# Two-layer network with recurrent, convolutional, windowed-attention and latent-attention branches

A Trainium2 kernel in Tile, and a series of changes to it. Each change is traced through the code, then its result is given.

The kernel runs `NL = 2` layers over 768 columns, 256 of context and 512 of input, held as eight feature tiles. Dense products run on PE as three passes over high and low float32r parts, and queued generators in `self.flow` feed these passes between the steps of the recurrent branch. That branch handles four head pairs: `rwkv_prep` builds the scaled keys, `rwkv_gram` and `chunk_front` prepare the chunks, `rwkv_chunk` carries the state, and `rwkv_post` normalises the result and stores it in DRAM. Within this part PE keeps the written order through `tc.manual_schedule`, while Tile draws the semaphores and hands each tag's slots on as earlier tiles lose their last reader. The window, latent-attention and `merge` stages then read the spilled tensors back.

## The inputs

The reference program's inputs, by name, type and shape:

~~~text
x: float32 [1, 512, 1024]
c: float32 [1, 1024]
ctx: float32 [1, 256, 1024]
c_ctx: float32 [1024]
norm_w: float32 [2, 1024]
ada_w: float32 [2, 1024, 3072]
ada_b: float32 [2, 3072]
w_in: float32 [2, 1024, 10016]
rwkv_mu: float32 [2, 1664]
rwkv_w0: float32 [2, 2, 512]
rwkv_w_up: float32 [2, 2, 64, 512]
rwkv_a0: float32 [2, 2, 512]
rwkv_a_up: float32 [2, 2, 64, 512]
rwkv_k_k: float32 [2, 512]
rwkv_k_a: float32 [2, 512]
rwkv_r_k: float32 [2, 8, 64]
rwkv_gn_w: float32 [2, 512]
rwkv_gn_b: float32 [2, 512]
conv_w: float32 [2, 31, 512]
conv_b: float32 [2, 512]
conv_ln_w: float32 [2, 512]
conv_ln_b: float32 [2, 512]
attn_sink: float32 [2, 8]
mla_q_norm: float32 [2, 256]
mla_q_up: float32 [2, 256, 768]
mla_kv_norm: float32 [2, 128]
mla_kv_up: float32 [2, 128, 1024]
w_branch: float32 [2, 4, 512, 1024]
w_out: float32 [2, 1024, 1024]
final_norm_w: float32 [1024]
~~~

## The kernel

This version passes the check below. Parts that the changes do not touch are left out, as marked.

~~~python
import math
from contextlib import ExitStack
from itertools import chain
import numpy as np
import concourse.bass as bass
import concourse.tile as tile
from concourse import mybir
F32 = mybir.dt.float32
F32R = mybir.dt.float32r
BF16 = mybir.dt.bfloat16
AF = mybir.ActivationFunctionType
ALU = mybir.AluOpType
AX = mybir.AxisListType
PSUM = bass.MemoryType.PSUM
DRAM = bass.MemoryType.DRAM
D = 1024
KT = 8
TC, TX = 256, 512
TT_ = TC + TX
NL = 2
SEG_C, SEG_X = (0, TC), (TC, TT_)
C0 = math.exp(-0.5)
NCH = TT_ // 64
NCC = TC // 64
GT, GC, NG = 256, 4, 3
HALVES = [32 * h + 16 * m + j for m in range(2) for h in range(2) for j in range(16)]
TILES = {}
def _tile_columns():
    cols = []
    def add(name, lst):
        TILES[name] = len(cols)
        cols.append(list(lst) + [-1] * (128 - len(lst)))
# ... lines 33 to 64 left out
def branch_rows(b, i):
    if b == 2:
        return list(range(64 * i, 64 * i + 64)) + list(range(64 * (4 + i), 64 * (4 + i) + 64))
    return list(range(128 * i, 128 * i + 128))
COLS = _tile_columns()
NT = len(COLS)
PAR = {}
# ... lines 72 to 79 left out
NPAR = _par_layout()
CST = {}
def _constants():
# ... lines 83 to 85 left out
    def add(name, a):
        nonlocal off
        CST[name] = (off, a.shape[1])
        parts.append(a.astype(f))
        off += a.shape[1]
# ... lines 91 to 94 left out
    add("mask", np.tile(np.concatenate([strict, incl], 1), (2, 1)))
    add("blk", np.kron(np.eye(2), np.ones((64, 64))))
    add("ones", np.ones((128, 128)))
    add("scan", np.tile((np.arange(GT) % 64 != 0).astype(f)[None], (128, 1)))
    add("sel", (np.arange(128)[:, None] % 32 == np.arange(2)[None, :]).astype(f))
    return np.concatenate(parts, 1)
CONST = _constants()
NCONST = CONST.shape[1]
def _rope_tables():
# ... lines 104 to 122 left out
    return np.concatenate([np.tile(c, (2, 1)), np.tile(s, (2, 1)), m, lo, hi], 1).astype(f)
ROPE = _rope_tables()
def pack(inp):
    f = np.float32
    A = {k: np.asarray(v) for k, v in inp.items()}
# ... lines 128 to 144 left out
    out["w_up"] = np.tile(up.reshape(NL, 4, 64, 512), (1, 1, 2, 1))
# ... lines 146 to 151 left out
    def put(name, a):
        o, n = PAR[name]
        par[:, :, o:o + n] = a.reshape(NL, n, 128).transpose(0, 2, 1)
# ... lines 155 to 168 left out
    return {k: np.ascontiguousarray(v) for k, v in out.items()}
def drain(steps):
    while True:
        try:
            next(steps)
        except StopIteration as e:
            return e.value
class Net:
    def __init__(self, es, tc, a, out, taps=None):
# ... lines 178 to 181 left out
        self.cp = es.enter_context(tc.tile_pool(name="const", bufs=1))
        self.hp = es.enter_context(tc.tile_pool(name="hx", bufs=KT))
        self.wp = es.enter_context(tc.tile_pool(name="w", bufs=2))
        self.ps = es.enter_context(tc.tile_pool(name="ps", bufs=1, space=PSUM))
        self.dr = es.enter_context(tc.tile_pool(name="dr", bufs=1, space=DRAM))
        self.cst = self.cp.tile([128, NCONST], F32, name="cst")
        nc.sync.dma_start(self.cst, a["cst"])
    def n(self, s):
        self.uid += 1
        return f"{s}_{self.uid}"
    def c(self, name):
        o, n = CST[name]
        return self.cst[:, o:o + n]
    def pm(self, name, i=0, n=1):
        o, _ = PAR[name]
        return self.par[:, o + i:o + i + n]
    def pd(self, n=512):
        return self.ps.tile([128, n], F32, tag="d", name=self.n("d"), bufs=2)
    def pD(self, n):
        return self.psum("D", [128, 512], 4)[:, :n]
    def psum(self, tag, shape, bufs):
        return self.pp.tile(shape, F32, tag=tag, name=self.n(tag), bufs=bufs)
    def pA(self, shape):
        return self.psum("A", shape, 3)
    def pB(self, shape):
        return self.psum("B", shape, 1)
    def pE(self, shape):
        return self.psum("E", shape, 1)
    def pS(self):
        return self.psum("S", [128, 1024], 2)
    def pT(self, shape):
        return self.psum("T", shape, 1)
    def tap(self, name, ap):
        if name in self.taps:
            self.nc.sync.dma_start(self.taps[name], ap)
    def split_w(self, src, n=1024, pool=None, bufs=3, raws=None):
# ... lines 218 to 220 left out
        for o in range(0, n, 512):
            raw = (raws or self.wp).tile([128, 512], F32, tag="raw", name=self.n("raw"), bufs=3)
            hi = pool.tile([128, 512], F32R, tag="wh", name=self.n("wh"), bufs=bufs)
            lo = pool.tile([128, 512], F32R, tag="wl", name=self.n("wl"), bufs=bufs)
# ... lines 225 to 229 left out
        return out
    def passes(self, ps, wh, wl, xh, xl, first, last):
        mm = self.nc.tensor.matmul
        n = xh.shape[-1]
        yield n
        mm(ps, lhsT=wh, rhs=xh, start=first, stop=False)
        yield n
        mm(ps, lhsT=wh, rhs=xl, start=False, stop=False)
        yield n
        mm(ps, lhsT=wl, rhs=xh, start=False, stop=last)
    def mm3(self, *args):
        drain(self.passes(*args))
# ... lines 242 to 252 left out
    def dense(self, *args):
        return drain(self.dense_steps(*args))
    def proj_steps(self, l, name, segs):
        if (name, segs) in self.begun:
            return self.begun.pop((name, segs))
        return (yield from self.dense_steps(self.split_w(self.a["w_in"][l, TILES[name]]), self.hx, segs))
    def proj(self, *args):
        return drain(self.proj_steps(*args))
    def pull(self, columns):
        self.debt += columns
        while self.debt > 0 and self.flow:
            n = next(self.flow[0], None)
            if n is None:
                self.flow.pop(0)
            else:
                self.debt -= n
                self.left -= n
        if not self.flow:
            self.debt = 0
    def queue(self, steps, columns, at=None):
        self.flow.insert(len(self.flow) if at is None else at, steps)
        self.left += columns
    def finish(self, steps):
        while any(x is steps for x in self.flow):
            self.pull(512)
# ... lines 278 to 286 left out
    def silu_c(self, xp):
        nc, cp = self.nc, self.cp
        cT = xp.tile([128, 16], F32, name="cT")
        nc.sync.dma_start(cT, self.a["cT"])
        th = xp.tile([128, 16], F32, name="cth")
        nc.scalar.activation(th, cT, AF.Tanh, scale=0.5)
        nc.vector.tensor_scalar(out=th, in0=th, scalar1=0.5, scalar2=0.5, op0=ALU.mult, op1=ALU.add)
        self.sc = cp.tile([128, KT, 32], F32, name="silc")
# ... lines 295 to 297 left out
    def ada(self, pool, bufs, psum, l, fts, mod, par):
        nc = self.nc
        m = min(2, len(fts))
        for g in range(0, len(fts), m):
            bank = psum([128, 130 * m])
            ps, pm = bank[:, :128 * m], bank[:, 128 * m:]
            for x, ft in enumerate(fts[g:g + m]):
                for h in range(2):
                    raw = pool.tile([128, 512], F32, tag="araw", name=self.n("ada"), bufs=bufs)
# ... lines 307 to 310 left out
            s = pool.tile([128, 128 * m], F32, tag="adas", name=self.n("adas"), bufs=min(bufs, 2))
# ... lines 312 to 318 left out
    def ada_later(self, pool, mods):
# ... lines 320 to 322 left out
        def load(i):
            raws.append(pool.tile([128, 512], F32, tag="araw", name=self.n("ada"), bufs=ARAW))
            nc.sync.dma_start(raws[-1], self.a["ada_slim"][i])
# ... lines 326 to 328 left out
        for g in range(0, len(fts), 2):
            s = pool.tile([128, 256], F32, tag="adas", name=self.n("adas"), bufs=1)
# ... lines 331 to 349 left out
    def layer_params(self, l):
        nc, cp = self.nc, self.cp
        par = cp.tile([128, NPAR], F32, tag="par", name=f"par{l}", bufs=2)
        nc.sync.dma_start(par, self.a["par"][l])
        mod = cp.tile([128, 24, 2], F32, tag="mod", name=f"mod{l}", bufs=2)
        return par, mod
    def derived(self):
        nc = self.nc
        d = self.cp.tile([128, 64], F32, tag="dpar", name=self.n("dpar"), bufs=1)
        self.dp = {}
        off = 0
        for name, src, m, b in (("mu1", "mu", -1.0, 1.0), ("muh", "mu", 0.5, 0.0), ("w0h", "w0", 0.5, 0.0),
# ... lines 362 to 367 left out
            off += n
    def rstd(self, out, ps, scale, eps):
        nc = self.nc
        nc.vector.tensor_scalar(out=out, in0=ps, scalar1=scale, scalar2=eps, op0=ALU.mult, op1=ALU.add)
        nc.scalar.activation(out, out, AF.Sqrt)
        for i in range(0, out.shape[-1], 128):
            nc.vector.reciprocal(out[:, i:i + 128], out[:, i:i + 128])
    def norm_mod(self, pool, j, xt, sums):
        nc = self.nc
        if j == 0:
            self.modA = self.cp.tile([128, KT, 2], F32, tag="modA", name=self.n("modA"), bufs=1)
            self.hx = [(self.hp.tile([128, TT_], F32R, tag="hxh", name=self.n("hxh")),
                        self.hp.tile([128, TT_], F32R, tag="hxl", name=self.n("hxl"))) for k in range(KT)]
        A = self.modA
        s0, s1 = (SEG_C, SEG_X)[j]
        n = s1 - s0
        rs = pool.tile([128, n], F32, tag=f"rs{j}", name=self.n("rs"), bufs=1)
        self.rstd(rs, sums, 1.0 / D, 1e-6)
        for k in range(KT):
# ... lines 387 to 392 left out
            t = pool.tile([128, n], F32, tag=f"hxt{j}", name=self.n("hxt"), bufs=3)
# ... lines 394 to 398 left out
    def shift_mix(self, rp, ps, m, o):
        nc = self.nc
        n = o.shape[-1]
        f = rp.tile([128, TX + 2], F32, tag="f", name=self.n("f"), bufs=FB)
# ... lines 403 to 408 left out
    def rwkv(self, l, rp):
# ... lines 410 to 414 left out
        for tag, n, bufs in (("KB", 1024, 4), ("KR", 1024, 4), ("v2", 512, 4), ("KBt", 512, 2), ("VU", 512, 2),
                             ("X0", 256, 2), ("Xc", 128, 2), ("M", 128, 3), ("MD", 128, 2), ("o0", 256, 1),
                             ("o1", 512, 1), ("gsq", 256, 1), ("gb", 256, 1)) + (early if l else ()) + (("G", 1024, 7),):
            rp.tile([128, n], F32, tag=tag, name=self.n(tag), bufs=bufs)
        self.TM = rp.tile([128, 2 * NCH, 64], F32, tag="TM", name=self.n("TM"), bufs=1)
        right = ExitStack()
        self.rq = rq = right.enter_context(self.tc.tile_pool(name=f"q{l}", bufs=1, side="right", reuse_waits="tile"))
        for tag, n, bufs in (("wup", 512, 1), ("wul", 512, 1), ("r", GT, RB), ("tmp", GT, 4), ("kk", GT, 1),
                             ("th", GT, 1), ("kd", GT, 2), ("big", 1024, 3)):
            rq.tile([128, n], F32, tag=tag, name=self.n(tag), bufs=bufs)
        wa = self.dr.tile([2, 128, TT_], F32, name=self.n("wa"))
        self.rkv = {}
        def lora(segs):
            for ps, (s0, s1) in zip(self.proj(l, "wa", segs), segs):
                both = rp.tile([128, 2, TX], F32, tag="KB", name=self.n("wab"), bufs=4)
                x, hi = both[:, 0, :s1 - s0], both[:, 1, :s1 - s0]
                self.shift_mix(rp, ps, 12, x)
                nc.scalar.activation(x[0:64], x[0:64], AF.Tanh)
                nc.scalar.copy(hi.bitcast(F32R), x)
                nc.vector.tensor_tensor(out=x.bitcast(F32R), in0=x, in1=hi, op=ALU.subtract)
                nc.scalar.dma_start(wa[0, 0:64, s0:s1], hi[0:64])
                nc.scalar.dma_start(wa[0, 64:128, s0:s1], x[0:64])
                nc.scalar.dma_start(wa[1, 0:64, s0:s1], x[64:128])
                nc.scalar.dma_start(wa[1, 64:128, s0:s1], hi[64:128])
# ... lines 439 to 456 left out
        self.rwkv_proj(l, rp, 1)
        for steps, _ in units[:FIRST]:
            drain(steps)
        self.conv_taps(l, rp, 0, diag[-1])
        for unit in units[FIRST:]:
            self.queue(*unit)
        with self.tc.manual_schedule(engines={mybir.EngineType.PE}):
            st["front"] = drain(self.chunk_front(rp, st, 0))
            for p in range(4):
                st = self.rwkv_pair(l, rp, p, st, wa, right)
            while self.flow:
                self.pull(512)
    def rwkv_pair(self, l, rp, p, st, wa, right):
        nxt = small = proj = None
        if p < 3:
            nxt = self.rwkv_state(l, rp, p + 1)
            nxt["G"] = []
            small = self.rwkv_prep(rp, 0, wa, nxt)
        if p < 2:
            proj = self.rwkv_proj_steps(l, rp, p + 2)
            self.queue(proj, 24 * TT_ * 3 - (24 * TC if self.last else 0), min(1, len(self.flow)))
        gap = max(GAP_MIN, (self.left - (3 - p) * (WAIT + SLACK)) // (32 * (3 - p) + 36))
        for c in (0, 2, 4, 6):
            for n, _ in enumerate(self.rwkv_chunk(rp, st, c)):
                if small and n in (1, 4):
                    next(small, None)
                if nxt and c == 6 and n in (1, 4):
                    self.rwkv_gram(rp, nxt, 2 * (n // 3))
                self.pull(gap)
            if small and c in (2, 4):
                drain(small)
                small = None
            if c == 2 and not self.last:
                small = self.rwkv_post(rp, p, st, (0,))
        if nxt:
            small = chain(*(self.rwkv_prep(rp, g, wa, nxt) for g in range(1, NG)))
        for _ in self.rwkv_chunk(rp, st, 8):
            if small:
                next(small, None)
            self.pull(gap)
        for _ in small or ():
            self.pull(gap)
        diag = None
        if nxt:
            for c in range(4, NCH, 2):
                self.rwkv_gram(rp, nxt, c)
                self.pull(GRAM_GAP)
            diag = self.rwkv_inverse(rp, nxt)
            self.conv_taps(l, rp, p + 1, diag[-1])
        before = self.left
        for _ in self.rwkv_chunk(rp, st, 10):
            self.pull(gap)
        for _ in self.rwkv_post(rp, p, st, (1, 2)):
            self.pull(POST_GAP)
        if nxt:
            nxt["front"] = drain(self.chunk_front(rp, nxt, 0))
        if p == 3:
            self.window_rope()
        if proj:
            self.finish(proj)
        if nxt:
            self.pull(max(0, WAIT - (before - self.left)))
            self.rwkv_factors(nxt, *diag)
            self.pull(FACTOR_GAP)
        if p == 2:
            for name in ("ak", "av", "q0", "q1", "q2", "q3"):
                assert name in self.sp, name
            right.close()
            self.window_inputs(l)
        return nxt
    def rwkv_proj(self, *args):
        drain(self.rwkv_proj_steps(*args))
    def rwkv_proj_steps(self, l, rp, p, names="kvr", segs=(SEG_C, SEG_X)):
        nc = self.nc
        for nm in names:
            sg = (SEG_X,) if self.last and nm == "r" else segs
            if (nm, p) not in self.rkv:
                self.rkv[nm, p] = self.dr.tile([128, TT_], F32, tag=f"{nm}mix", name=self.n(f"{nm}mix"), bufs=4)
            pss = yield from self.proj_steps(l, f"{nm}{p}", sg)
            for ps, (s0, s1) in zip(pss, sg):
                t = self.stage(rp, s1 - s0)
                self.shift_mix(rp, ps, 4 * "rkv".index(nm) + p, t)
                nc.sync.dma_start(self.rkv[nm, p][:, s0:s1], t)
    def stage(self, rp, n):
        return rp.tile([128, TX], F32, tag="stg", name=self.n("stg"), bufs=STG)[:, :n]
    def rwkv_state(self, l, rp, p):
        nc = self.nc
        st = {"p": p, "KB": {}, "KR": {}, "v2": {}, "M": None, "o": {}}
        st["wup"] = self.rq.tile([128, 2, 2, 128], F32R, tag="wup", name=self.n("wup"), bufs=1)
        st["wul"] = self.rq.tile([128, 2, 2, 128], F32R, tag="wul", name=self.n("wul"), bufs=1)
        for x in range(2):
            raw = self.rq.tile([128, 256], F32, tag="tmp", name=self.n("wraw"), bufs=4)
# ... lines 549 to 552 left out
        st["Dl"] = rp.tile([128, 2, NCH], F32, tag="Dl", name=self.n("Dl"), bufs=2)
        st["bon"] = self.dr.tile([128, TT_], F32, tag="bon", name=self.n("bon"), bufs=2)
        return st
    def rwkv_prep(self, rp, g, wa, st):
# ... lines 557 to 561 left out
        for x in ((0,) if g == 0 else (1, 2) if g == 1 else ()):
            st["KB"][x] = rp.tile([128, 2, GC, 2, 64], F32, tag="KB", name=self.n("KB"), bufs=4)
            st["KR"][x] = rp.tile([128, GC, 2, 2, 64], F32, tag="KR", name=self.n("KR"), bufs=4)
            st["v2"][x] = rp.tile([128, GC, 2, 64], F32, tag="v2", name=self.n("v2"), bufs=4)
        dest = (g, (0, 2, 1)[g])
        ch = lambda ap: ap.rearrange("p (c t) -> p c t", t=64)
        T = lambda nm, tag="tmp", bufs=4: self.rq.tile([128, GT], F32, tag=tag, name=self.n(nm), bufs=bufs)
        V, S, P = nc.vector, nc.scalar, nc.gpsimd
# ... lines 570 to 572 left out
        big = self.rq.tile([128, 4, GT], F32, tag="big", name=self.n("kvx"), bufs=3)
# ... lines 574 to 576 left out
        if readout:
            nc.sync.dma_start(r, self.rkv["r", p][:, s0:s1])
        nc.sync.dma_start(xl, wa[:, :, s0:s1].rearrange("x p t -> p x t"))
        def lora(ps, x, d):
            nc.tensor.matmul(ps, lhsT=st["wup"][:, x, d], rhs=xl[:, x].bitcast(F32R), start=True, stop=False)
            nc.tensor.matmul(ps, lhsT=st["wul"][:, x, d], rhs=xl[:, x].bitcast(F32R), start=False, stop=True)
        nc.gpsimd.tensor_copy(st["v2"][dest[0]][:, :, 1, :], ch(v))
        S.copy(st["v2"][dest[1]][:, :, 0, :], ch(v)[:, ::-1, ::-1])
        sq = T("sq")
        S.activation(sq, k, AF.Square, scale=col("kk", p))
        ps = self.pE([128, n])
        nc.tensor.matmul(ps, lhsT=self.c("blk"), rhs=sq, start=True, stop=True)
        yield
        kk = T("kk", "kk", 1)
        V.tensor_scalar(out=kk, in0=ps, scalar1=1e-24, scalar2=None, op0=ALU.max)
        V.reciprocal(kk, kk)
        V.scalar_tensor_tensor(out=kk, in0=k, scalar=col("kk", p), in1=kk, op0=ALU.mult, op1=ALU.mult)
        kds = []
        for d in range(2):
            rv = (lambda ap: ap) if d == 0 else (lambda ap: ap[:, ::-1])
            KB, KR, c0 = st["KB"][dest[d]], st["KR"][dest[d]], GC * dest[d]
            dc = 4 * d + p
            ps = self.pE([128, 2, n])
            for x in range(2):
                lora(ps[:, x], x, d)
            yield
            th, lw = T("th", "th", 1), T("lw")
            S.activation(rv(lw), ps[:, 0], AF.Tanh, bias=dcol("w0h", dc), scale=0.5)
            S.activation(th, ps[:, 1], AF.Tanh, bias=dcol("a0h", dc), scale=0.5)
            kd = T("kd", "kd", 2)
            S.activation(kd, th, AF.Identity, bias=dcol("ka1", p), scale=dcol("kah", p))
            nc.vector.tensor_tensor(out=kd, in0=kd, in1=k, op=ALU.mult)
            kds.append(kd)
            V.scalar_tensor_tensor(out=th, in0=th, scalar=1.0, in1=kk, op0=ALU.add, op1=ALU.mult)
            V.tensor_scalar(out=lw, in0=lw, scalar1=-0.5 * C0, scalar2=-0.5 * C0, op0=ALU.mult, op1=ALU.add)
            L = T("L")
            V.tensor_tensor_scan(out=L, data0=self.c("scan"), data1=lw, initial=0.0, op0=ALU.mult, op1=ALU.add)
            E = self.rq.tile([128, GC, 65], F32, tag="E", name=self.n("E"), bufs=1)
            P.memset(E[:, :, 0:1], 1.0)
            S.activation(E[:, :, 1:65], ch(L), AF.Exp)
            S.activation(lw, L, AF.Exp, scale=-1.0)
            en = lw
            V.tensor_copy(Dl[:, d, c0:c0 + GC], E[:, :, 64])
            xk, xb = (1, 0) if d == 0 else (0, 1)
            V.scalar_tensor_tensor(out=KR[:, :, 0, d, :], in0=ch(rv(k)), scalar=col("kk", p), in1=E[:, :, 0:64],
                                   op0=ALU.mult, op1=ALU.mult)
            if readout:
                V.tensor_tensor(out=KR[:, :, 1, d, :], in0=ch(rv(r)), in1=E[:, :, 1:65], op=ALU.mult)
            V.tensor_tensor(out=KB[:, d, :, xk, :], in0=ch(rv(kd)), in1=ch(en), op=ALU.mult)
            V.scalar_tensor_tensor(out=KB[:, d, :, xb, :], in0=ch(rv(th)), scalar=0.5, in1=ch(en),
                                   op0=ALU.mult, op1=ALU.mult)
        if readout:
# ... lines 629 to 636 left out
    def rwkv_gram(self, rp, st, c):
        nc = self.nc
        mask = self.c("mask")
        x, cl = c // GC, c % GC
        KB, KR = st["KB"][x], st["KR"][x]
        w = 64 if (self.last and x == 0) else 128
        G = rp.tile([128, 2, 2, 2, 128], F32, tag="G", name=self.n("G"), bufs=NCH // 2 + 1)
        st["G"].append(G)
        pss = [self.pA([128, 2, 2, 128]) for j in range(2)]
        for i in range(2):
            for d in range(2):
                for j in range(2):
                    rows = slice(64 * j, 64 * j + 64)
                    nc.tensor.matmul(pss[j][:, i, d, :w],
                                     lhsT=KB[rows, d, cl + i].rearrange("p a b -> p (a b)"),
                                     rhs=KR[rows, cl + i, 0:w // 64, d, :],
                                     start=True, stop=True)
        for j, ps in enumerate(pss):
            nc.vector.tensor_tensor(out=G[:, j, :, :, :w].rearrange("p i d w -> p (i d) w"),
                                    in0=ps[:, :, :, :w].rearrange("p i d w -> p (i d) w"),
                                    in1=mask[:, :w].unsqueeze(1).to_broadcast([128, 4, w]), op=ALU.mult)
    def rwkv_inverse(self, rp, st):
        nc = self.nc
        V, S, P = nc.vector, nc.scalar, nc.gpsimd
        Gs = st["G"]
        nb = 2 * NCH
        T = lambda nm: self.rq.tile([128, 32, 32], F32, tag="big", name=self.n(nm), bufs=3)
        AT, B, X = T("AT"), T("B"), T("X")
# ... lines 665 to 673 left out
        if self.last_tap is not None:
            self.tc.add_manual_dep(first.ins, self.last_tap.name, mybir.DependencyInfo(
# ... lines 676 to 678 left out
        tmp = self.rq.tile([128, 256], F32, tag="Xt", name=self.n("Xt"), bufs=1)
# ... lines 680 to 685 left out
        U, TA = T("U"), T("TA")
# ... lines 687 to 689 left out
    def rwkv_factors(self, st, U, TA, _):
        nc = self.nc
        S, P = nc.scalar, nc.gpsimd
        TM, nb = self.TM, 2 * NCH
        Y = self.rq.tile([128, 32, 32], F32, tag="big", name=self.n("Y"), bufs=3)
# ... lines 695 to 725 left out
    def chunk_front(self, rp, st, c):
        nc = self.nc
        V, S, mm = nc.vector, nc.scalar, nc.tensor.matmul
        half = (slice(0, 64), slice(64, 128))
        ident = self.c("ident")
        g, cl = c // GC, c % GC
        KB, v2, G = st["KB"][g], st["v2"][g], st["G"][c // 2]
        T = lambda nm, shape, bufs=2: rp.tile(shape, F32, tag=nm, name=self.n(nm), bufs=bufs)
        psa = self.pA([128, 2, 2, 128])
        psb = self.pA([128, 2, 2, 2, 64])
        for i in range(2):
            for d in range(2):
                nc.tensor.transpose(psa[:, i, d], KB[:, d, cl + i].rearrange("p a b -> p (a b)"), ident)
        for i in range(2):
            nc.tensor.transpose(psb[:, 0, i].rearrange("p a b -> p (a b)"),
                                v2[:, cl + i].rearrange("p a b -> p (a b)"), ident)
        KBt = T("KBt", [128, 2, 2, 2, 64])
        VU = T("VU", [128, 2, 2, 2, 64])
        X0 = T("X0", [128, 2, 2, 64])
        S.copy(KBt.rearrange("p i d j n -> p (i d j n)"), psa.rearrange("p i d n -> p (i d n)"))
        for d in range(2):
            h = half[1 - d]
            V.tensor_copy(VU[h, d], psb[h, 0])
        yield
        for i in range(2):
            for j in range(2):
                for d in range(2):
                    h = half[1 - d]
                    mm(psb[half[d], 1, i, j], lhsT=G[h, j, i, d, 0:64], rhs=VU[h, d, i, j], start=True, stop=True)
        S.mul(X0, psb[:, 1], -1.0)
        return KBt, VU, X0
    def rwkv_chunk(self, rp, st, c):
# ... lines 758 to 763 left out
        T = lambda nm, shape, bufs=2: rp.tile(shape, F32, tag=nm, name=self.n(nm), bufs=bufs)
        read = not (self.last and g == 0)
        Ms = []
        for i in range(2):
            M = st["M"]
            Ms.append(M)
            D = Dl[:, :, c + i:c + i + 1]
# ... lines 771 to 774 left out
            X = X0[:, i]
            if M is not None:
# ... lines 777 to 779 left out
                X = T("Xc", [128, 2, 64])
# ... lines 781 to 794 left out
            if c + i < NCH - 1:
                for d in range(2):
                    for j in range(2):
                        mm(q[half[j], d], lhsT=KBt[:, i, d, j], rhs=VU[:, d, i, j], start=True, stop=True)
                st["M"] = M2 = T("M", [128, 2, 64], 3)
                if M is None:
                    V.tensor_tensor(out=M2, in0=q, in1=D.to_broadcast([128, 2, 64]), op=ALU.mult)
                else:
                    MD = T("MD", [128, 2, 64])
# ... lines 804 to 807 left out
            if i == 0:
                yield
        if read:
            po = self.pA([128, 2, 2, 64])
            for i in range(2):
                for d in range(2):
                    for j in range(2):
                        mm(po[half[j], d, i], lhsT=VU[:, d, i, j], rhs=G[:, j, i, d, 64:128],
                           start=(i, d) == (0, 0), stop=False)
            for i in range(2):
                for d in range(2):
                    for j in range(2):
                        if Ms[i] is not None:
                            mm(po[half[j], d, i], lhsT=Ms[i][half[j], d], rhs=KR[half[j], cl + i, 1, d, :],
                               start=False, stop=(i, d) == (1, 1))
            sg, e0, e1 = (0, 0, NCC) if g == 0 else (1, NCC, NCH)
            if c == e0:
                st["o"][sg] = rp.tile([128, 64 * (e1 - e0)], F32, tag=f"o{sg}", name=self.n("o"), bufs=1)
            o = st["o"][sg]
            for d in range(2):
# ... lines 828 to 832 left out
                else:
                    V.tensor_tensor(out=dst, in0=dst, in1=po[:, d], op=ALU.add)
        yield
    def rwkv_post(self, rp, p, st, groups):
        nc = self.nc
        V, S = nc.vector, nc.scalar
        for g in groups:
            n = GT
            s0, s1 = GT * g, GT * g + GT
            b = 0 if g == 0 else s0 - TC
            x = st["o"][min(g, 1)][:, b:b + n]
            two = g == NG - 1
            bv = rp.tile([128, n], F32, tag="X0" if two else "gb", name=self.n("bl"), bufs=2 if two else 1)
            nc.sync.dma_start(bv, st["bon"][:, s0:s1])
            ps = self.pE([128, n])
            nc.tensor.matmul(ps, lhsT=self.c("blk"), rhs=x, start=True, stop=True)
            yield
            V.scalar_tensor_tensor(out=x, in0=ps, scalar=-1.0 / 64, in1=x, op0=ALU.mult, op1=ALU.add)
            sq = rp.tile([128, n], F32, tag="X0" if two else "gsq", name=self.n("gsq"), bufs=2 if two else 1)
            S.activation(sq, x, AF.Square)
            ps = self.pE([128, n])
            nc.tensor.matmul(ps, lhsT=self.c("blk"), rhs=sq, start=True, stop=True)
            yield
            V.tensor_scalar(out=sq, in0=ps, scalar1=1.0 / 64, scalar2=64e-5, op0=ALU.mult, op1=ALU.add)
            S.activation(sq, sq, AF.Sqrt)
            V.reciprocal(sq, sq)
            V.tensor_tensor(out=x, in0=x, in1=sq, op=ALU.mult)
            S.activation(x, x, AF.Identity, bias=self.pm("gnb", p), scale=self.pm("gnw", p))
            V.tensor_tensor(out=x, in0=x, in1=bv, op=ALU.add)
            nc.sync.dma_start(self.y[0][:, p, s0:s1], x)
    def side_units(self, l, rp):
        nc = self.nc
        V, S = nc.vector, nc.scalar
        both = (SEG_C, SEG_X)
        full = both if l < NL - 1 else (SEG_X,)
        self.sp, self.cv = {}, self.dr.tile([128, 4, TT_], F32, name=self.n("cv"))
        def store(name, t, s0, s1):
            if name not in self.sp:
                self.sp[name] = self.dr.tile([128, TT_], F32, tag="sp" + name, name=self.n("sp" + name), bufs=1)
            nc.sync.dma_start(self.sp[name][:, s0:s1], t)
        def plain(name, segs):
            pss = yield from self.proj_steps(l, name, segs)
            for ps, (s0, s1) in zip(pss, segs):
                t = self.stage(rp, s1 - s0)
                S.copy(t, ps)
                store(name, t, s0, s1)
# ... lines 879 to 888 left out
        def gate(b, i):
            pss = yield from self.proj_steps(l, f"z{b}{i}", full)
            for ps, (s0, s1) in zip(pss, full):
                t = self.stage(rp, s1 - s0)
                S.activation(t, ps, AF.Tanh, scale=0.5)
                V.scalar_tensor_tensor(out=t, in0=t, scalar=1.0, in1=ps, op0=ALU.add, op1=ALU.mult)
                store(f"z{b}{i}", t, s0, s1)
        def mix(b, f):
            pss = yield from self.proj_steps(l, f"g{b}{f}", full)
            for ps, (s0, s1) in zip(pss, full):
                t = self.stage(rp, s1 - s0)
                S.activation(t, ps, AF.Tanh, scale=0.5)
                store(f"g{b}{f}", t, s0, s1)
# ... lines 902 to 909 left out
    def conv_taps(self, l, rp, i, after):
        nc, tc = self.nc, self.tc
        V, S = nc.vector, nc.scalar
        with tc.high_priority(-1000000), tc.issue_after(after):
            for s0, s1 in (SEG_C, SEG_X) if l < NL - 1 else (SEG_X,):
                n = s1 - s0
                u = rp.tile([128, TX + 30], F32, tag="cu", name=self.n("cu"), bufs=1)
# ... lines 917 to 919 left out
                acc = rp.tile([128, TX], F32, tag="cacc", name=self.n("cacc"), bufs=1)[:, :n]
# ... lines 921 to 932 left out
    def conv_norm(self, l, cp):
        nc = self.nc
        V, S, P_ = nc.vector, nc.scalar, nc.gpsimd
        wide = lambda ap: ap.unsqueeze(1).to_broadcast([128, 4, CN])
        for s0 in range(TC if l == NL - 1 else 0, TT_, CN)[::-1]:
            x = cp.tile([128, 4, CN], F32, tag="cx", name=self.n("cx"), bufs=1)
            t = cp.tile([128, 4, CN], F32, tag="ctmp", name=self.n("ctmp"), bufs=1)
            r = t[:, 2]
            def total(a):
                nc.vector.tensor_tensor(out=t[:, 0:2], in0=a[:, 0:2], in1=a[:, 2:4], op=ALU.add)
                nc.vector.tensor_tensor(out=r, in0=t[:, 0], in1=t[:, 1], op=ALU.add)
# ... lines 944 to 962 left out
    def softmax(self, ap, rows, scale, sink=None):
        nc = self.nc
        V, S = nc.vector, nc.scalar
        n = len(rows)
        st = ap.tile([128, 6, 4], F32, tag="st", name=self.n("st"), bufs=3)
# ... lines 968 to 984 left out
    def pt_copy(self, out, in_):
        self.alt = getattr(self, "alt", 0) + 1
        if self.alt % 2:
            self.nc.scalar.copy(out, in_)
        else:
            self.nc.vector.tensor_copy(out, in_)
# ... lines 991 to 1003 left out
    def halves(self, pool, out, acc, tag):
        t = pool.tile([128, acc.shape[-1]], F32, tag=tag, name=self.n(tag), bufs=1)
        self.nc.scalar.copy(t[0:64], acc[64:128])
        self.nc.vector.tensor_tensor(out=out, in0=acc[0:64], in1=t[0:64], op=ALU.add)
    def window_inputs(self, l):
        nc = self.nc
        self.wr = ExitStack()
        self.wq = ap = self.wr.enter_context(self.tc.tile_pool(name=f"wq{l}", bufs=1, side="right", reuse_waits="tile"))
        self.rt = ap.tile([128, 2 * TX + 256], F32, tag="rope", name=self.n("rope"), bufs=1)
        nc.sync.dma_start(self.rt[:, :2 * TX], self.a["rope"][:, :2 * TX])
        nc.sync.dma_start(self.rt[:, 2 * TX:], self.a["rope"][:, 3 * TX:])
        self.ak = ap.tile([128, TT_], F32, tag="ak", name=self.n("ak"), bufs=1)
        nc.sync.dma_start(self.ak, self.sp["ak"])
        self.aq = self.window_queries(TC, TT_)
        self.av = ap.tile([128, TT_], F32, tag="av", name=self.n("av"), bufs=1)
        nc.sync.dma_start(self.av, self.sp["av"])
        wide = ap.tile([128, 2 * TT_], F32, tag="akh", name=self.n("qr"), bufs=1)
        self.partners = [self.rotated("ak")] + [self.rotated(f"q{i}", wide[:, TX * i:TX * i + TX]) for i in range(3)]
    def rotated(self, name, t=None):
        if t is None:
            t = self.wq.tile([128, TX], F32, tag="rtmp", name=self.n("rtmp"), bufs=1)
        for r in range(0, 128, 32):
            self.nc.sync.dma_start(t[r:r + 32], self.sp[name][r ^ 32:(r ^ 32) + 32, TC:])
        return t
    def window_queries(self, s0, s1):
        q = self.wq.tile([128, 4, TX], F32, tag="aq", name=self.n("aq"), bufs=1)[:, :, :s1 - s0]
        for i in range(4):
            self.nc.sync.dma_start(q[:, i], self.sp[f"q{i}"][:, s0:s1])
        return q
    def window_rope(self):
        nc = self.nc
        rt = self.rt
        cos, sin = rt[:, 0:TX], rt[:, TX:2 * TX]
        self.mk = mk = self.wq.tile([128, 3, 128], BF16, tag="wmask", name=self.n("wmask"), bufs=1)
        nc.vector.tensor_copy(mk[:, 0:2], rt[:, 2 * TX:].rearrange("p (a b) -> p a b", a=2))
        nc.vector.tensor_copy(mk[:, 2], self.c("ident"))
        for i, x in enumerate([self.ak[:, TC:]] + [self.aq[:, j] for j in range(4)]):
            t = self.partners[i] if i < 4 else self.rotated("q3")
            nc.vector.tensor_tensor(out=t, in0=t, in1=sin, op=ALU.mult)
            nc.vector.tensor_tensor(out=x, in0=x, in1=cos, op=ALU.mult)
            nc.gpsimd.tensor_tensor(out=x, in0=x, in1=t, op=ALU.add)
            if i == 3:
                self.window_keys()
    def window_keys(self):
        nc, k = self.nc, self.ak
        self.kh = self.wq.tile([128, 2, TT_], F32R, tag="akh", name=self.n("akh"), bufs=1)
        for kv in range(2):
            rows = slice(64 * kv, 64 * kv + 64)
            for half in (rows, slice(64 - 64 * kv, 128 - 64 * kv)):
                nc.scalar.copy(self.kh[half, kv], k[rows])
    def window(self, l, ap, nxt):
        nc = self.nc
        V, S, P_ = nc.vector, nc.scalar, nc.gpsimd
# ... lines 1057 to 1060 left out
        sk8 = self.cp.tile([128, 8], F32, tag="sk8", name=self.n("sk8"), bufs=1)
        V.tensor_scalar(out=sk8, in0=self.pm("sink", 0, 8), scalar1=8.0, scalar2=None, op0=ALU.mult)
        vt = ap.tile([128, 6, 128], F32, tag="avt", name=self.n("avt"), bufs=1)
# ... lines 1064 to 1068 left out
        kl = [self.wq.tile([128, TT_], F32R, tag=tag, name=self.n("akl"), bufs=1) for tag in ("av", "rope")]
# ... lines 1070 to 1077 left out
        def stack(q, kv):
            t = ap.tile([128, 512], F32R, tag="aqs", name=self.n("aqs"), bufs=2)
# ... lines 1080 to 1106 left out
        for seg in full[::-1]:
# ... lines 1108 to 1111 left out
            for b in range(nb):
# ... lines 1113 to 1115 left out
                st = ap.tile([128, 4, 128], F32, tag="aO", name=self.n("aO"), bufs=2)
                for kv in range(2):
                    P = ap.tile([128, 5, 4, 128], F32, tag="aP", name=self.n("aP"), bufs=2)[:, :nk]
# ... lines 1119 to 1132 left out
    def hilo(self, pool, src, tag, rows=128, bufs=1):
        n = src.shape[-1]
        hi = pool.tile([128, n], F32R, tag=tag + "h", name=self.n(tag + "h"), bufs=bufs)
        lo = pool.tile([128, n], F32R, tag=tag + "l", name=self.n(tag + "l"), bufs=bufs)
        self.nc.scalar.copy(hi[:rows], src)
        self.nc.vector.tensor_tensor(out=lo[:rows], in0=src, in1=hi[:rows].bitcast(F32), op=ALU.subtract)
        return hi, lo
    def mla(self, l, ap):
        nc = self.nc
        V, S, P_ = nc.vector, nc.scalar, nc.gpsimd
# ... lines 1143 to 1145 left out
        rp = ap.tile([128, TX], F32, tag="rope", name=self.n("ropem"), bufs=1)
        nc.sync.dma_start(rp, self.a["rope"][:, 2 * TX:3 * TX])
        def load(name, s0, s1, tag):
            t = ap.tile([128, s1 - s0], F32, tag=tag, name=self.n(name), bufs=1)
            nc.sync.dma_start(t, self.sp[name][:, s0:s1])
            return t
        def weights(src, tag):
            w = ap.tile([128, src.shape[-1]], F32, tag="mwr", name=self.n("mw"), bufs=2)
            nc.sync.dma_start(w, src)
            return self.hilo(ap, w, tag)
        def normed(xs, par):
            n = xs[0].shape[-1]
            r = ap.tile([128, n], F32, tag="mO", name=self.n("mrs"), bufs=1)
            ps = self.pS()[:, :n]
            for i, x in enumerate(xs):
                sq = ap.tile([128, n], F32, tag="mtmp", name=self.n("msq"), bufs=1) if i else r
# ... lines 1162 to 1171 left out
        ck = ap.tile([128, TT_], F32, tag="ck", name=self.n("ck"), bufs=1)
        ckh = ap.tile([128, TT_], F32R, tag="mKh", name=self.n("ckh"), bufs=1)
        ckl = ap.tile([128, TT_], F32R, tag="mKl", name=self.n("ckl"), bufs=1)
# ... lines 1175 to 1180 left out
        vt = ap.tile([128, 6, 512], F32, tag="mvt", name=self.n("mvt"), bufs=1)
# ... lines 1182 to 1187 left out
        Kh = ap.tile([128, TT_], F32R, tag="mKh", name=self.n("mKh"), bufs=1)
        Kl = ap.tile([128, TT_], F32R, tag="mKl", name=self.n("mKl"), bufs=1)
        rr = slice(64, 96)
        kr = load("kr", TC, TT_, "mqh")
        t = ap.tile([128, TX], F32, tag="mtmp", name=self.n("mt"), bufs=1)
# ... lines 1193 to 1201 left out
        def readout(P, h, s0, s1):
# ... lines 1203 to 1206 left out
            st = ap.tile([128, n], F32, tag="mO", name=self.n("mO"), bufs=1)
            self.halves(ap, st[rows], acc, "mOh")
            nc.sync.dma_start(self.y[3][rows, h // 2, s0:s1], st[rows])
        for s0, s1 in full[::-1]:
# ... lines 1211 to 1217 left out
            for hp in range(4):
                qw = weights(self.a["q_up"][l][:, 512 * hp:512 * hp + 512], "mw")
                ku = ap.tile([128, 128], F32, tag="mku", name=self.n("mku"), bufs=2)
                nc.sync.dma_start(ku, self.a["kv_up"][l][:, 128 * hp:128 * hp + 128])
                for hh in range(2):
# ... lines 1223 to 1235 left out
                    qf = ap.tile([128, n], F32, tag="mtmp", name=self.n("mqf"), bufs=1)
# ... lines 1237 to 1251 left out
                    P = ap.tile([128, 6, 4, 128], F32, tag="mP", name=self.n("mP"), bufs=2)
                    P = P.rearrange("p k i q -> p (k i q)")[:, :nk * n].rearrange("p (k i q) -> p k i q", i=nb, q=128)
# ... lines 1254 to 1259 left out
    def merge(self, l, mp, gp, order, nmp, nxt):
        nc = self.nc
        V, S, P_ = nc.vector, nc.scalar, nc.gpsimd
# ... lines 1263 to 1266 left out
        ep = es.enter_context(self.tc.tile_pool(name=f"e{l}", bufs=1, reuse_waits="tile"))
        for n, b in enumerate(order):
            up, nb = ((gp, 1), (ep, 2))[n // 3]
            us = []
            for i in range(4):
                y = up.tile([128, TT_], F32, tag="yl", name=self.n("yl"), bufs=nb)
                nc.sync.dma_start(y[:, t0:t1], self.y[b][:, i, t0:t1])
                zt = up.tile([128, TT_], F32, tag="zt", name=self.n("zt"), bufs=nb)
                nc.sync.dma_start(zt[:, t0:t1], self.sp[f"z{b}{i}"][:, t0:t1])
                V.tensor_tensor(out=zt[:, t0:t1], in0=zt[:, t0:t1], in1=y[:, t0:t1], op=ALU.mult)
                uh = up.tile([128, TT_], F32R, tag="uh", name=self.n("uh"), bufs=4)
                ul = up.tile([128, TT_], F32R, tag="ul", name=self.n("ul"), bufs=4)
# ... lines 1279 to 1281 left out
            for f in range(8):
                th = gp.tile([128, TT_], F32, tag="gt", name=self.n("gt"), bufs=2)
# ... lines 1284 to 1290 left out
                if first:
                    m[f] = mp.tile([128, TT_], F32, tag="m", name=self.n("m"), bufs=8)
# ... lines 1293 to 1301 left out
        op = es.enter_context(self.tc.tile_pool(name=f"o{l}", bufs=1, reuse_waits="tile"))
        if not last:
            self.pp = nmp.enter_context(self.tc.tile_pool(name=f"ps0{l + 1}", bufs=1, space=PSUM, reuse_waits="tile"))
            self.np = nmp.enter_context(self.tc.tile_pool(name=f"nm{l + 1}", bufs=1, side="right", reuse_waits="tile"))
            for tag in ("wh", "wl"):
                self.np.tile([128, 512], F32R, tag=tag, name=self.n(tag), bufs=6)
        ms = []
        for f in range(8):
            pool, th, tl, nb = (self.hp, "hxh", "hxl", None) if last else (gp, "uh", "ul", 4) if f < 4 else (op, "mh", "ml", 4)
            hi = pool.tile([128, TT_], F32R, tag=th, name=self.n("mh"), bufs=nb)
            lo = pool.tile([128, TT_], F32R, tag=tl, name=self.n("ml"), bufs=nb)
# ... lines 1313 to 1315 left out
        g = self.cp.tile([128, 8, 2], F32, tag="g4", name=self.n("g4"), bufs=1)
# ... lines 1317 to 1321 left out
        acc = gp.tile([128, TT_], F32, tag="zt", name=self.n("sqs"), bufs=1)
        sums = {h: self.pr.tile([128, h[1] - h[0]], F32, tag=f"R{i}", name=self.n("R"), bufs=1)
                for i, h in enumerate(parts)}
        for f, sg in steps:
            u0, u1 = sg[0][0], sg[-1][1]
            x = op.tile([128, TT_], F32, tag="xr", name=self.n("xr"), bufs=2)
            nc.sync.dma_start(x[:, u0:u1], self.x_res[f][:, u0:u1])
            if xn[f] is None:
                xn[f] = mp.tile([128, TT_], F32, tag="m", name=self.n("xn"), bufs=8)
# ... lines 1331 to 1340 left out
            sq = acc if f == 0 else gp.tile([128, TT_], F32, tag="gt", name=self.n("sq"), bufs=2)
# ... lines 1342 to 1355 left out
    def final_norm(self, pool, xn, ps, s0, s1):
        nc = self.nc
        n = s1 - s0
        y = pool.tile([128, KT, n], F32, tag="fy", name=self.n("fy"), bufs=2)
        for k in range(KT):
            nc.scalar.activation(y[:, k], xn[k][:, s0:s1], AF.Identity, scale=self.pm("fnw", k))
        rs = pool.tile([128, n], F32, tag="frs", name=self.n("frs"), bufs=2)
# ... lines 1363 to 1369 left out
    def run(self):
        nc, tc, a = self.nc, self.tc, self.a
        self.low_engine = nc.gpsimd
        self.y = [self.dr.tile([128, 4, TT_], F32, name=f"y{b}") for b in range(4)]
        xt, held = [], ExitStack()
        xp = held.enter_context(tc.tile_pool(name="x0", bufs=1))
        self.silu_c(xp)
        for k in range(KT):
            t = xp.tile([128, TT_], F32, name=f"x{k}")
# ... lines 1379 to 1385 left out
        pp = held.enter_context(tc.tile_pool(name="ps0", bufs=1, space=PSUM, reuse_waits="tile"))
# ... lines 1387 to 1390 left out
        acc = xp.tile([128, TT_], F32, name="sqs")
        nc.scalar.activation(acc, xt[0], AF.Square)
        for k in range(1, KT):
            sq = xp.tile([128, TT_], F32, tag="sq", name=self.n("sq"), bufs=2)
# ... lines 1395 to 1401 left out
        pool = nmp.enter_context(tc.tile_pool(name="nm0", bufs=1, reuse_waits="tile"))
        for j in range(2):
            self.norm_mod(pool, j, xt, sums[j])
        for l in range(NL):
# ... lines 1406 to 1409 left out
            with tc.tile_pool(name=f"p1{l}", bufs=4, reuse_waits="tile") as rp, \
                    tc.tile_pool(name=f"ps1{l}", bufs=1, space=PSUM, reuse_waits="tile") as self.pp:
# ... lines 1412 to 1415 left out
            mp = held.enter_context(tc.tile_pool(name=f"m{l}", bufs=1, reuse_waits="tile"))
            with tc.tile_pool(name=f"g{l}", bufs=1, reuse_waits="tile") as gp:
                self.gp = gp
                with tc.tile_pool(name=f"ps2{l}", bufs=1, space=PSUM, reuse_waits="tile") as self.pp:
                    with tc.tile_pool(name=f"w{l}", bufs=1, reuse_waits="tile") as ap:
                        self.window(l, ap, nxt)
                    self.wr.close()
                    with tc.tile_pool(name=f"l{l}", bufs=1, reuse_waits="tile") as ap:
# ... lines 1424 to 1426 left out
                self.pr = held.enter_context(tc.tile_pool(name=f"psr{l}", bufs=1, space=PSUM, reuse_waits="tile"))
                xt = self.merge(l, mp, gp, (0, 1, 2, 3), nmp, nxt)
                pool = self.np
            if l < NL - 1:
                x1 = self.dr.tile([KT, 128, TT_], F32, name="x1")
# ... lines 1432 to 1435 left out
CONV_AT = 3
CN = 256
BP = (1, 0)
WARM = 8
ARAW = 2
ASTEP = 1
PRIO = (0, 1000000)
FB, STG = 2, 2
RB = 1
FIRST = 3
GAP_MIN = 1536
WAIT, SLACK = 72000, 9000
GRAM_GAP, POST_GAP, FACTOR_GAP = 1024, 3072, 2048
AHEAD = tuple([(2, 7 - i) for i in range(n)] for n in (3, 8))
WA_SCALE = 64 ** -0.5
MLA_SCALE = 96 ** -0.5
def kernel(**inputs):
# ... lines 1453 to 1456 left out
    aps = {k: nc.dram_tensor(f"in_{k}", v.shape, mybir.dt.from_np(v.dtype), kind="ExternalInput").ap()
           for k, v in arrays.items()}
    out = nc.dram_tensor("out_y", (KT, 128, TX), F32, kind="ExternalOutput").ap()
# ... lines 1460 to 1465 left out
~~~

## The check

Each version is built for the chip and then run in the instruction-level simulator with its race detector on. The run must end, and the outputs must be finite and agree with the reference within bounds. A version can fail by a data race (a PSUM bank conflict among them), a semaphore race, a deadlock, NaN or inf, wrong values, a read of memory that it has not written, or a refusal by the build. The simulator fills memory that was never written with NaN and refuses most reads of bytes that still belong to an earlier tile. Tile gives a tile its slot at its first write; tiles of one tag take their slots in the order in which the code first writes them, while other ready work may be reordered; a deadlock over slots is found when the kernel is built.

## Change 1, to the kernel above

~~~diff
--- before.py
+++ after.py
@@ -1,6 +1,5 @@
 import math
 from contextlib import ExitStack
-from itertools import chain
 import numpy as np
 import concourse.bass as bass
 import concourse.tile as tile
@@ -475,27 +474,29 @@
         if p < 2:
             proj = self.rwkv_proj_steps(l, rp, p + 2)
             self.queue(proj, 24 * TT_ * 3 - (24 * TC if self.last else 0), min(1, len(self.flow)))
-        gap = max(GAP_MIN, (self.left - (3 - p) * (WAIT + SLACK)) // (32 * (3 - p) + 36))
+        gap = max(GAP_MIN, (self.left - (3 - p) * (WAIT + SLACK)) // (42 * (3 - p) + 36))
         for c in (0, 2, 4, 6):
             for n, _ in enumerate(self.rwkv_chunk(rp, st, c)):
-                if small and n in (1, 4):
+                if small and n in (1, 3, 4):
                     next(small, None)
                 if nxt and c == 6 and n in (1, 4):
                     self.rwkv_gram(rp, nxt, 2 * (n // 3))
                 self.pull(gap)
-            if small and c in (2, 4):
+            if small and c == 2:
                 drain(small)
                 small = None
-            if c == 2 and not self.last:
-                small = self.rwkv_post(rp, p, st, (0,))
+        small = []
         if nxt:
-            small = chain(*(self.rwkv_prep(rp, g, wa, nxt) for g in range(1, NG)))
+            small = [self.rwkv_prep(rp, g, wa, nxt) for g in range(1, NG)]
         for _ in self.rwkv_chunk(rp, st, 8):
-            if small:
-                next(small, None)
             self.pull(gap)
-        for _ in small or ():
-            self.pull(gap)
+            for _ in range(2):
+                while small and next(small[0], True):
+                    small.pop(0)
+                if small:
+                    self.pull(gap)
+        for steps in small:
+            drain(steps)
         diag = None
         if nxt:
             for c in range(4, NCH, 2):
@@ -506,10 +507,10 @@
         before = self.left
         for _ in self.rwkv_chunk(rp, st, 10):
             self.pull(gap)
-        for _ in self.rwkv_post(rp, p, st, (1, 2)):
-            self.pull(POST_GAP)
         if nxt:
             nxt["front"] = drain(self.chunk_front(rp, nxt, 0))
+        for _ in self.rwkv_post(rp, p, st):
+            self.pull(POST_GAP)
         if p == 3:
             self.window_rope()
         if proj:
@@ -596,18 +597,21 @@
             rv = (lambda ap: ap) if d == 0 else (lambda ap: ap[:, ::-1])
             KB, KR, c0 = st["KB"][dest[d]], st["KR"][dest[d]], GC * dest[d]
             dc = 4 * d + p
-            ps = self.pE([128, 2, n])
-            for x in range(2):
-                lora(ps[:, x], x, d)
+            ps = self.pE([128, n])
+            lora(ps, 1, d)
             yield
-            th, lw = T("th", "th", 1), T("lw")
-            S.activation(rv(lw), ps[:, 0], AF.Tanh, bias=dcol("w0h", dc), scale=0.5)
-            S.activation(th, ps[:, 1], AF.Tanh, bias=dcol("a0h", dc), scale=0.5)
+            th = T("th", "th", 1)
+            S.activation(th, ps, AF.Tanh, bias=dcol("a0h", dc), scale=0.5)
             kd = T("kd", "kd", 2)
             S.activation(kd, th, AF.Identity, bias=dcol("ka1", p), scale=dcol("kah", p))
             nc.vector.tensor_tensor(out=kd, in0=kd, in1=k, op=ALU.mult)
             kds.append(kd)
             V.scalar_tensor_tensor(out=th, in0=th, scalar=1.0, in1=kk, op0=ALU.add, op1=ALU.mult)
+            ps = self.pE([128, n])
+            lora(ps, 0, d)
+            yield
+            lw = T("lw")
+            S.activation(rv(lw), ps, AF.Tanh, bias=dcol("w0h", dc), scale=0.5)
             V.tensor_scalar(out=lw, in0=lw, scalar1=-0.5 * C0, scalar2=-0.5 * C0, op0=ALU.mult, op1=ALU.add)
             L = T("L")
             V.tensor_tensor_scan(out=L, data0=self.c("scan"), data1=lw, initial=0.0, op0=ALU.mult, op1=ALU.add)
@@ -813,13 +817,13 @@
                 for d in range(2):
                     for j in range(2):
                         mm(po[half[j], d, i], lhsT=VU[:, d, i, j], rhs=G[:, j, i, d, 64:128],
-                           start=(i, d) == (0, 0), stop=False)
+                           start=(i, d) == (0, 0), stop=Ms[i] is None)
             for i in range(2):
                 for d in range(2):
                     for j in range(2):
                         if Ms[i] is not None:
                             mm(po[half[j], d, i], lhsT=Ms[i][half[j], d], rhs=KR[half[j], cl + i, 1, d, :],
-                               start=False, stop=(i, d) == (1, 1))
+                               start=False, stop=True)
             sg, e0, e1 = (0, 0, NCC) if g == 0 else (1, NCC, NCH)
             if c == e0:
                 st["o"][sg] = rp.tile([128, 64 * (e1 - e0)], F32, tag=f"o{sg}", name=self.n("o"), bufs=1)
@@ -833,10 +837,10 @@
                 else:
                     V.tensor_tensor(out=dst, in0=dst, in1=po[:, d], op=ALU.add)
         yield
-    def rwkv_post(self, rp, p, st, groups):
+    def rwkv_post(self, rp, p, st):
         nc = self.nc
         V, S = nc.vector, nc.scalar
-        for g in groups:
+        for g in range(1 if self.last else 0, NG):
             n = GT
             s0, s1 = GT * g, GT * g + GT
             b = 0 if g == 0 else s0 - TC
~~~

It splits each two-part lora bank in `rwkv_prep` into two `pE` tiles, reworks how prep steps are spread over the chunks, sets `stop` per output, and runs one full `rwkv_post` after `chunk_front`. Two things are to be checked: whether each single-buffered `E` tile is read before its successor is written, and whether the two `X0` slots cover `chunk_front` and `rwkv_post` in the new order.

In each direction `lora(ps, 1, d)` fills an `E` tile read only by `S.activation(th, ps, AF.Tanh, ...)`. `lora(ps, 0, d)` fills the next, read by the `lw` activation. Each reader is written before the next `pE` call and needs no later matmul, so the slot passes on.

Tag `X0` has two slots. At p = 0 `chunk_front` writes the next pair's `X0` before `rwkv_post`, and only that pair's chunk 0 reads it: one slot. At `g == 2`, `bv` takes the other and `sq` needs a third. `bv` lives until `in1=bv`, whose `x` has been multiplied by `sq`. `X0` lives until chunk 0, whose recurrence needs PE matmuls, and PE's written order puts them behind the matmul with `rhs=sq`. `sq` waits for either slot, and both wait for `sq`: deadlock.

The `stop` edits are not the cause. With `Ms[0]` None, `(0, 0)` closes its group and `(0, 1)` follows with `start=False`. Slots are settled earlier, during scheduling, and on the chip `last_mm` has no effect, as the Trainium skill's "PSUM — Partial Sum Buffer" states.

Verdict: it deadlocks.

Result: the version deadlocked.

~~~text
DeadlockException: Deadlock detected!
Tile dpar_2898_16627 (needed by I-16628, InstTensorScalarPtr from kernel.py::364) is waiting for a slot of tag 'dpar' of pool 'const' (bufs=1); all of that tag's slots are held by dpar_94_496.
Tile sk8_4247_23848 (needed by I-23849, InstTensorScalarPtr from kernel.py::1066) is waiting for a slot of tag 'sk8' of pool 'const' (bufs=1); all of that tag's slots are held by sk8_1512_8966.
Tile f_792_4523 (needed by I-4524, InstMemset from kernel.py::402) is waiting for a slot of tag 'f' of pool 'p10' (bufs=2); all of that tag's slots are held by f_760_4322, f_762_4330.
Tile E_773_4372 (needed by I-4373, InstMemset from kernel.py::619) is waiting for a slot of tag 'E' of pool 'q0' (bufs=1); all of that tag's slots are held by E_750_4267.
[cut]
~~~

## Change 2, to the kernel above

~~~diff
--- before.py
+++ after.py
@@ -475,27 +475,29 @@
         if p < 2:
             proj = self.rwkv_proj_steps(l, rp, p + 2)
             self.queue(proj, 24 * TT_ * 3 - (24 * TC if self.last else 0), min(1, len(self.flow)))
-        gap = max(GAP_MIN, (self.left - (3 - p) * (WAIT + SLACK)) // (32 * (3 - p) + 36))
+        gap = max(GAP_MIN, (self.left - (3 - p) * (WAIT + SLACK)) // (42 * (3 - p) + 36))
         for c in (0, 2, 4, 6):
             for n, _ in enumerate(self.rwkv_chunk(rp, st, c)):
-                if small and n in (1, 4):
+                if small and n in (1, 3, 4):
                     next(small, None)
                 if nxt and c == 6 and n in (1, 4):
                     self.rwkv_gram(rp, nxt, 2 * (n // 3))
                 self.pull(gap)
-            if small and c in (2, 4):
+            if small and c == 2:
                 drain(small)
                 small = None
-            if c == 2 and not self.last:
-                small = self.rwkv_post(rp, p, st, (0,))
+        small = []
         if nxt:
-            small = chain(*(self.rwkv_prep(rp, g, wa, nxt) for g in range(1, NG)))
+            small = [self.rwkv_prep(rp, g, wa, nxt) for g in range(1, NG)]
         for _ in self.rwkv_chunk(rp, st, 8):
-            if small:
-                next(small, None)
             self.pull(gap)
-        for _ in small or ():
-            self.pull(gap)
+            for _ in range(2):
+                while small and next(small[0], True):
+                    small.pop(0)
+                if small:
+                    self.pull(gap)
+        for steps in small:
+            drain(steps)
         diag = None
         if nxt:
             for c in range(4, NCH, 2):
@@ -506,7 +508,7 @@
         before = self.left
         for _ in self.rwkv_chunk(rp, st, 10):
             self.pull(gap)
-        for _ in self.rwkv_post(rp, p, st, (1, 2)):
+        for _ in self.rwkv_post(rp, p, st):
             self.pull(POST_GAP)
         if nxt:
             nxt["front"] = drain(self.chunk_front(rp, nxt, 0))
@@ -608,6 +610,11 @@
             nc.vector.tensor_tensor(out=kd, in0=kd, in1=k, op=ALU.mult)
             kds.append(kd)
             V.scalar_tensor_tensor(out=th, in0=th, scalar=1.0, in1=kk, op0=ALU.add, op1=ALU.mult)
+            ps = self.pE([128, n])
+            lora(ps, 0, d)
+            yield
+            lw = T("lw")
+            S.activation(rv(lw), ps, AF.Tanh, bias=dcol("w0h", dc), scale=0.5)
             V.tensor_scalar(out=lw, in0=lw, scalar1=-0.5 * C0, scalar2=-0.5 * C0, op0=ALU.mult, op1=ALU.add)
             L = T("L")
             V.tensor_tensor_scan(out=L, data0=self.c("scan"), data1=lw, initial=0.0, op0=ALU.mult, op1=ALU.add)
@@ -833,10 +840,10 @@
                 else:
                     V.tensor_tensor(out=dst, in0=dst, in1=po[:, d], op=ALU.add)
         yield
-    def rwkv_post(self, rp, p, st, groups):
+    def rwkv_post(self, rp, p, st):
         nc = self.nc
         V, S = nc.vector, nc.scalar
-        for g in groups:
+        for g in range(1 if self.last else 0, NG):
             n = GT
             s0, s1 = GT * g, GT * g + GT
             b = 0 if g == 0 else s0 - TC
~~~

It adds a second x=0 lora matmul, yield and `lw` activation to `rwkv_prep`, respaces the prep steps, and makes `rwkv_post` handle all its groups after chunk 10. Two things are to be checked: whether the four `tmp` slots and one `E` slot are freed in time for both `lw` and `ps` tiles, and whether `o0` keeps its values until `rwkv_post` reads them.

The first `E` tile is read by two activations, `rv(lw)` from `ps[:, 0]` and `th` from `ps[:, 1]`. Both are written before the second `pE` call, so for the slot its matmul waits on earlier ACT work. That tile feeds the second `lw` activation alone.

Tag `tmp` has four slots, and a direction now takes three: two `lw` and `L`. The first `lw` loses its name before anything reads it, so its slot is free once written. The second repeats the same product, bias and scale. In the second direction a slot may have to come from the first direction's `L` or `lw`; their readers, up to the `KB` writes, stand earlier and need nothing from the second. Every wait points backwards.

Tile `o0` has one slot, filled in chunks 0 and 2. Group 0 of `rwkv_post` reads all 256 columns after chunk 10, and only the next pair's chunk 0 asks for `o0` again, behind that store to `self.y[0]`. In the last layer `read` is false for group 0, and the range begins at 1. The values last until they are used.

Verdict: it passes the check.

Result: the version passed the check.

## Change 3, on top of change 2

~~~diff
--- before.py
+++ after.py
@@ -598,13 +598,11 @@
             rv = (lambda ap: ap) if d == 0 else (lambda ap: ap[:, ::-1])
             KB, KR, c0 = st["KB"][dest[d]], st["KR"][dest[d]], GC * dest[d]
             dc = 4 * d + p
-            ps = self.pE([128, 2, n])
-            for x in range(2):
-                lora(ps[:, x], x, d)
+            ps = self.pE([128, n])
+            lora(ps, 1, d)
             yield
-            th, lw = T("th", "th", 1), T("lw")
-            S.activation(rv(lw), ps[:, 0], AF.Tanh, bias=dcol("w0h", dc), scale=0.5)
-            S.activation(th, ps[:, 1], AF.Tanh, bias=dcol("a0h", dc), scale=0.5)
+            th = T("th", "th", 1)
+            S.activation(th, ps, AF.Tanh, bias=dcol("a0h", dc), scale=0.5)
             kd = T("kd", "kd", 2)
             S.activation(kd, th, AF.Identity, bias=dcol("ka1", p), scale=dcol("kah", p))
             nc.vector.tensor_tensor(out=kd, in0=kd, in1=k, op=ALU.mult)
~~~

It replaces the two-part lora bank at the top of the direction loop in `rwkv_prep` with a tile for x=1 only, leaving `lw` to the later x=0 matmul. Two things are to be checked: whether `th` and `lw` each take the lora product and bias meant for them, and whether `th` is read from its `E` tile before the x=0 tile takes that slot.

`lora` takes `st["wup"][:, x, d]` and `xl[:, x]`, and `xl` is loaded from `wa`. Row 0 of `wa` holds the high and low parts of `x[0:64]` after its `Tanh`, which is the decay input; row 1 holds those of `x[64:128]`. The top tile now carries `lora(ps, 1, d)`, read with `dcol("a0h", dc)` into `th`. The lower tile carries `lora(ps, 0, d)`, read with `dcol("w0h", dc)` into `lw`. In the version it starts from, half 1 went to `th` and half 0 to `lw` with those same biases, so each result keeps its product. `lw` is first used after its own activation, in the following `V.tensor_scalar`.

Tag `E` of PSUM has one slot. The x=1 tile has one reader, `S.activation(th, ps, ...)`, written before `ps` is rebound. The x=0 matmul must wait for that read. The read needs the x=1 matmuls, which precede the x=0 matmul in PE's order, and the single `th` slot, freed by the previous direction's `KB` write. That write depends on no later matmul, so the slot changes hands in order and both values are right.

Verdict: it passes the check.

Result: the version passed the check.

## Change 4, on top of change 3

~~~diff
--- before.py
+++ after.py
@@ -508,7 +508,7 @@
         before = self.left
         for _ in self.rwkv_chunk(rp, st, 10):
             self.pull(gap)
-        for _ in self.rwkv_post(rp, p, st):
+        for _ in self.rwkv_post(rp, p, st, (1, 2)):
             self.pull(POST_GAP)
         if nxt:
             nxt["front"] = drain(self.chunk_front(rp, nxt, 0))
@@ -838,10 +838,10 @@
                 else:
                     V.tensor_tensor(out=dst, in0=dst, in1=po[:, d], op=ALU.add)
         yield
-    def rwkv_post(self, rp, p, st):
+    def rwkv_post(self, rp, p, st, groups):
         nc = self.nc
         V, S = nc.vector, nc.scalar
-        for g in range(1 if self.last else 0, NG):
+        for g in groups:
             n = GT
             s0, s1 = GT * g, GT * g + GT
             b = 0 if g == 0 else s0 - TC
~~~

It gives `rwkv_post` a `groups` parameter again and passes `(1, 2)` at its one call in `rwkv_pair`, in place of a range that depends on `self.last`. Two things are to be checked: whether `st["o"][1]` is complete when groups 1 and 2 read it, and whether every column of `self.y[0]` that `merge` loads has been written in each layer.

`st["o"][1]` is created at `c == e0`, which is 4, with 64 × 8 = 512 columns, and chunks 4, 6, 8 and 10 write it. The `rwkv_post` call stands after the loop over `self.rwkv_chunk(rp, st, 10)`. Groups 1 and 2 read it at `b` = 0 and `b` = 256, so they see a finished tile.

`self.y[0]` is a DRAM tile of 768 columns for each p, made once in `run`. Its store is the last line of `rwkv_post`, `self.y[0][:, p, s0:s1]` with `s0 = GT * g`. Groups 1 and 2 give columns 256 to 767. Columns 0 to 255 belong to group 0, and the only call in `rwkv_pair` no longer names it.

Layer 1 can spare those columns, since its `merge` loads only the columns of `SEG_X`. Layer 0 cannot: it fills `o0` in chunks 0 and 2, and layer 1 still projects `k` and `v` over `SEG_C`. The layer 0 `merge` therefore loads a `y` whose first 256 of 768 columns were never written. The simulator's fill makes them NaN, for every p.

Verdict: it produces NaN or inf.

Result: the version produced NaN or inf.

~~~text
NonfiniteError: y0_71 has 32768 nan elements, 33.33333333333333%
~~~
